# A change to a kernel

A Trainium2 kernel in Tile. Each change is traced through the code before it is run; then its result is given, and at the end why.

## The inputs

From the reference program:

~~~python
D_MODEL = 1024
BATCH = 1
SEQ = 1024
DEPTH = 1
CHUNK = 64
Q_BLOCK = 128
FOX_HEADS = 8
FOX_HEAD_DIM = 64
FOX_WIDTH = FOX_HEADS * FOX_HEAD_DIM
DIFF_HEADS = 4
DIFF_HEAD_DIM = 64
DIFF_V_DIM = 2 * DIFF_HEAD_DIM
DIFF_WIDTH = DIFF_HEADS * DIFF_V_DIM
N_BRANCH = 2
IN_COLS = 3 * FOX_WIDTH + FOX_HEADS + 3 * DIFF_WIDTH + N_BRANCH * D_MODEL
N_GROUPS = 4
EXPERTS_PER_GROUP = 8
N_EXPERTS = N_GROUPS * EXPERTS_PER_GROUP
TOP_K_EXPERT = 2
D_EXPERT = D_MODEL // 2
MOE_BLOCK = 128
EPS = 1e-6
kernel_name = "fox_diffattn_hiermoe_hybrid_block"
_drawn_inputs = setup_inputs
def setup_inputs(seed: int = 0) -> dict:
    key = jax.random.key(seed)
    ks = jax.random.split(key, 24)
    n = jax.random.normal
    f = jnp.float32
    L = DEPTH
    return {
        "x": n(ks[0], (BATCH, SEQ, D_MODEL), f),
        "g_mix": 1.0 + 0.01 * n(ks[1], (L, D_MODEL), f),
        "w_in": n(ks[2], (L, D_MODEL, IN_COLS), f) * D_MODEL ** -0.5,
        "b_fgate": 1.0 + 0.5 * n(ks[3], (L, FOX_HEADS), f),
        "b_gate": 0.1 * n(ks[4], (L, N_BRANCH * D_MODEL), f),
        "lam_q1": 0.1 * n(ks[5], (L, DIFF_HEAD_DIM), f),
        "lam_k1": 0.1 * n(ks[6], (L, DIFF_HEAD_DIM), f),
        "lam_q2": 0.1 * n(ks[7], (L, DIFF_HEAD_DIM), f),
        "lam_k2": 0.1 * n(ks[8], (L, DIFF_HEAD_DIM), f),
        "g_subln": 1.0 + 0.01 * n(ks[9], (L, DIFF_V_DIM), f),
        "w_pa": n(ks[10], (L, FOX_WIDTH, D_MODEL), f) * FOX_WIDTH ** -0.5,
        "w_pb": n(ks[11], (L, DIFF_WIDTH, D_MODEL), f) * DIFF_WIDTH ** -0.5,
        "w_o": n(ks[12], (L, D_MODEL, D_MODEL), f) * D_MODEL ** -0.5,
        "g_moe": 1.0 + 0.01 * n(ks[13], (L, D_MODEL), f),
        "w_group": n(ks[14], (L, D_MODEL, N_GROUPS), f) * D_MODEL ** -0.5,
        "b_group": 0.01 * n(ks[15], (L, N_GROUPS), f),
        "w_expert": n(ks[16], (L, D_MODEL, N_EXPERTS), f) * D_MODEL ** -0.5,
        "b_expert": 0.01 * n(ks[17], (L, N_GROUPS, EXPERTS_PER_GROUP), f),
        "w1": n(ks[18], (L, N_EXPERTS, D_MODEL, D_EXPERT), f) * D_MODEL ** -0.5,
        "w3": n(ks[19], (L, N_EXPERTS, D_MODEL, D_EXPERT), f) * D_MODEL ** -0.5,
        "w2": n(ks[20], (L, N_EXPERTS, D_EXPERT, D_MODEL), f) * D_EXPERT ** -0.5,
        "g_final": 1.0 + 0.01 * n(ks[21], (D_MODEL,), f),
    }
def setup_inputs(seed=0):
    import zlib
    import numpy as np
    out = dict(_drawn_inputs(seed))
    spreads = {}
    factors = {'g_mix': 2.918,
     'lam_q1': 8.0,
     'g_subln': 4.982,
     'g_moe': 2.984,
     'b_group': 8.0,
     'b_expert': 5.699,
     'g_final': 5.491}
    for name, (base, spread) in spreads.items():
        noise = np.random.default_rng([zlib.crc32(name.encode()), seed]).standard_normal(out[name].shape)
        drawn = base * np.exp(spread * noise) if base else spread * noise
        out[name] = __import__('jax').numpy.asarray(drawn.astype(out[name].dtype))
    for name, factor in factors.items():
        out[name] = (out[name] * factor).astype(out[name].dtype)
    return out
~~~

## The kernel

This version passes the check below. Parts that the changes do not touch are left out, as marked.

~~~python
import math
from contextlib import ExitStack
import concourse.bass as bass
import concourse.tile as tile
from concourse import mybir
from concourse._compat import with_exitstack
F32 = mybir.dt.float32
F32R = mybir.dt.float32r
BF16 = mybir.dt.bfloat16
I32 = mybir.dt.int32
AF = mybir.ActivationFunctionType
OP = mybir.AluOpType
AX = mybir.AxisListType
PSUM = bass.MemoryType.PSUM
S = 1024
D = 1024
NT = S // 128
KC = D // 128
FOX_H = 8
DIFF_H = 4
N_EXP = 32
N_GRP = 4
PER_GRP = 8
D_EXP = 512
EPS = 1e-6
NEG = -1e30
# ... lines 27 to 33 stand in the diff
def split(nc, hi, lo, src, scale=None):
    if scale is None:
        nc.scalar.activation(hi, src, AF.Copy)
        nc.vector.tensor_tensor(lo, src, f32(hi), op=OP.subtract)
    else:
        nc.scalar.activation(hi, src, AF.Copy, scale=scale)
        nc.vector.scalar_tensor_tensor(lo, src, scale, f32(hi), op0=OP.mult, op1=OP.subtract)
class Block:
    def __init__(self, ctx, tc, a):
        self.ctx, self.tc, self.nc, self.a = ctx, tc, tc.nc, a
        self.dbg = {}
    def pool(self, st, name, bufs=1, **kw):
        return st.enter_context(self.tc.tile_pool(name=name, bufs=bufs, reuse_waits="tile", **kw))
    def dram(self, name, shape, dt):
        return self.tc.dram_tile(shape, dt, name=name)
    def constants(self):
# ... lines 50 to 53 left out
        self.ident = c.tile([128, 128], F32, name="ident")
        nc.vector.tensor_scalar(self.ident, jp, 0.0, None, op0=OP.is_equal)
# ... lines 56 to 59 left out
        self.before = c.tile([128, 128], BF16, name="before")
        nc.vector.tensor_scalar(self.before, jp, 0.0, None, op0=OP.is_gt)
# ... lines 62 to 79 left out
        for i in range(2):
            nc.vector.scalar_tensor_tensor(lt[:, 2 * i], lt[:, 2 * i], 1.0, lt[:, 2 * i + 1],
                                           op0=OP.mult, op1=OP.mult, accum_out=ls[:, i:i + 1])
# ... lines 83 to 86 left out
    def bcast(self, ap, n=128):
        ap = ap if len(ap.shape) == 1 else ap.rearrange(
            " ".join("abcd"[:len(ap.shape)]) + " -> (" + " ".join("abcd"[:len(ap.shape)]) + ")")
        return bass.AP(tensor=ap.tensor, offset=ap.offset, ap=[[0, n], [1, ap.shape[0]]])
    def rstd(self, pool, ss, n, tag):
        nc = self.nc
        m = pool.tile([128, 1], F32, name=tag + "m")
        nc.vector.tensor_scalar(m, ss, 1.0 / n, EPS, op0=OP.mult, op1=OP.add)
        r = pool.tile([128, 1], F32, name=tag + "r")
        nc.gpsimd.tensor_tensor(r, m, self.mhalf[:, 0:1], op=OP.pow)
# ... lines 97 to 105 stand in the diff
        with ExitStack() as st:
            wp = self.pool(st, "wv", 2)
            xp = self.pool(st, "xs", 2)
            gp = self.pool(st, "gm", 1)
            pp = self.pool(st, "pz1", 2, space=PSUM)
            gm = gp.tile([128, D], F32, name="gm")
            W = {}
            def load_w(c):
                c0, w = ((C_FV, 256), (C_FV + 256, 264), (C_DV, 256), (C_DV + 256, 256))[c]
                raw = wp.tile([128, KC, 264], F32, name="wraw")
                hi = wp.tile([128, KC, 264], F32R, name="whi")
                lo = wp.tile([128, KC, 264], F32R, name="wlo")
                src = a["w_in"][0].rearrange("(c p) n -> p c n", p=128)
                for k in range(0, KC, 4):
                    nc.sync.dma_start(raw[:, k:k + 4, :w], src[:, k:k + 4, c0:c0 + w])
                    split(nc, hi[:, k:k + 4, :w], lo[:, k:k + 4, :w], raw[:, k:k + 4, :w])
                W[c] = hi, lo, w
            def norm(t):
                xt = xp.tile([128, D], F32, name="xt")
# ... lines 125 to 128 left out
                ss = xp.tile([128, 1], F32, name="ss")
# ... lines 130 to 133 left out
                    ps = pp.tile([128, 4, 128], F32, name="pt")
# ... lines 135 to 138 left out
            def values(c, t):
                hi, lo, w = W[c]
                ps = pp.tile([128, 264], F32, name="pv")
                tk = slice(t * 128, (t + 1) * 128)
# ... lines 143 to 146 left out
                nh, dv = (4, 64) if c < 2 else (2, 128)
                vs = xp.tile([128, 512], F32R, name="vs", bufs=3)
                v = vs.rearrange("p (h s d) -> p h s d", h=nh, s=2)
                src = ps[:, :256].rearrange("p (h d) -> p h d", h=nh)
# ... lines 151 to 167 left out
    def stage_forget(self):
        nc = self.nc
        self.fscr = self.dram("fscr", [FOX_H, S], F32)
        with ExitStack() as st:
            p = self.pool(st, "fg")
            pp = self.pool(st, "pfg", space=PSUM)
# ... lines 174 to 189 left out
            nc.vector.tensor_scalar(tri, ji, 0.0, None, op0=OP.is_ge)
            ps = pp.tile([64, S], F32, name="pf")
            for hb in range(2):
                js = [j for j in range(NT) if j * 128 < (hb + 1) * 512]
                for j in js:
                    k0 = max(hb * 512, j * 128)
                    nc.tensor.matmul(ps[:, k0:(hb + 1) * 512], st_[:, j], tri[:, k0 - j * 128:(hb + 1) * 512 - j * 128],
                                     start=(j == 0), stop=(j == js[-1]))
            t1 = p.tile([8, S], F32, name="t1")
            nc.scalar.activation(t1, ps[32:40], AF.Copy)
            nc.vector.scalar_tensor_tensor(t1, ps[0:8], -1.0, t1, op0=OP.mult, op1=OP.subtract)
            nc.sync.dma_start(self.fscr, t1)
    def z2_setup(self, st):
        self.qscr_f = self.dram("qscr_f", [FOX_H, 128, S], F32)
        self.kscr_f = self.dram("kscr_f", [FOX_H, 128, S], F32)
# ... lines 205 to 213 stand in the diff
        raw = self.wzp.tile([128, KC, 128], F32, name="zraw")
        hi = self.wzp.tile([128, KC, 128], F32R, name="zhi")
        lo = self.wzp.tile([128, KC, 128], F32R, name="zlo")
        nc.sync.dma_start(raw, src[:, :, c0:c0 + 128])
        nc.scalar.activation(hi, raw, AF.Copy)
        nc.gpsimd.tensor_tensor(lo, raw, f32(hi), op=OP.subtract)
        for hb in range(2):
            tk = slice(hb * 512, (hb + 1) * 512)
            ps = self.ppz.tile([128, 512], F32, name="pz")
            for k in range(KC):
                nc.tensor.matmul(ps, hi[:, k], self.hT[0][:, k, tk], start=(k == 0), stop=False)
                nc.tensor.matmul(ps, hi[:, k], self.hT[1][:, k, tk], start=False, stop=False)
                nc.tensor.matmul(ps, lo[:, k], self.hT[0][:, k, tk], start=False, stop=(k == KC - 1))
            sh = self.szp.tile([128, 512], F32, name="sh")
# ... lines 228 to 230 left out
            else:
                sl = self.szp.tile([128, 512], F32, name="sl")
# ... lines 233 to 240 left out
    def z2_gates(self):
        for j in range(16):
            self.z2_chunk(C_G + 128 * j, "g", self.gscr, j)
    def att_setup(self, st):
        nc = self.nc
        self.oscr = [self.dram(f"oscr{s}", [D, S], F32) for s in range(2)]
# ... lines 247 to 249 left out
        self.vp = self.pool(st, "v", 3)
        self.tp = self.pool(st, "te", 4)
        self.ptp = self.pool(st, "PT", 3)
        self.sp = self.pool(st, "small", 8)
# ... lines 254 to 260 stand in the diff
        n = (i + 1) * 128
        t = self.tp.tile([128, S], F32, name="te")
        nm = None
        for c0 in range(0, n, 512):
            w = min(512, max(256, n - c0))
            v = min(512, n - c0)
            ps = self.pps.tile([128, 512], F32, name="ps")
# ... lines 268 to 272 left out
            m = self.sp.tile([128, 1], F32, name="nm")
            nc.vector.tensor_tensor_reduce(out=t[:, c0:c0 + v], in0=ps[:, :v], in1=bias[:, c0:c0 + v], scale=-1.0,
                                           scalar=3.0e38 if nm is None else nm, op0=OP.add, op1=OP.min, accum_out=m)
# ... lines 276 to 289 left out
            ps = self.ppt.tile([128, 4, 128], F32, name="pt")
# ... lines 291 to 310 left out
    def store_o(self, row, m, hb, o32):
        nc = self.nc
        hi = self.op.tile([128, 512], F32R, name="ohi")
        lo = self.op.tile([128, 512], F32R, name="olo")
# ... lines 315 to 317 left out
    def fox_head(self, h):
# ... lines 319 to 322 left out
        V = None
        for hb in range(2):
            Q, Qx = self.load_q(self.qscr_f, h, hb)
            if V is None:
                V = self.vp.tile([128, NT, 128], F32R, name="v")
                nc.sync.dma_start(f32(V), self.vscr_f.rearrange("(b p) h d -> p b h d", p=128)[:, :, h])
            po = self.ppo.tile([128, 512], F32, name="po")
# ... lines 330 to 341 left out
            pr = self.ppt.tile([128, 512], F32, name="pt")
# ... lines 343 to 363 left out
    def diff_head(self, h):
# ... lines 365 to 368 left out
        V = None
        for hb in range(2):
            Q = [self.load_q(self.qscr_d, 2 * h + c, hb) for c in range(2)]
            if V is None:
                V = []
                for s in range(2):
                    V.append(self.vp.tile([128, NT, 128], F32R, name="v"))
                    nc.sync.dma_start(f32(V[s]), self.vscr_d.rearrange("(b p) h d -> p b h d", p=128)
                                      [:, :, h, s * 128:(s + 1) * 128])
            po = self.ppo.tile([128, 512], F32, name="po")
# ... lines 379 to 395 left out
            sq = self.op.tile([128, 512], F32, name="sq", bufs=1)
            nc.scalar.activation(sq, po, AF.Square)
            pr = self.ppt.tile([128, 512], F32, name="pt")
            for b in range(4):
                nc.tensor.matmul(pr[:, b:b + 1], sq[:, b * 128:(b + 1) * 128], self.ones1, start=True, stop=True)
            ms = self.sp.tile([128, 4], F32, name="ms")
            nc.vector.scalar_tensor_tensor(ms, pr[:, 0:4], 1.0 / 128, rsum, op0=OP.mult, op1=OP.add)
            rc = self.sp.tile([128, 4], F32, name="rc")
            nc.gpsimd.tensor_tensor(rc, ms, self.mhalf[:, 0:4], op=OP.pow)
            pr2 = self.ppt.tile([128, 512], F32, name="pt")
            self.row_bcast(pr2, rc, 128)
            rb = self.op.tile([128, 512], F32, name="rb", bufs=1)
            nc.scalar.activation(rb, pr2, AF.Copy)
# ... lines 409 to 508 stand in the diff
        nc.sync.dma_start(self.tbl.rearrange("(e s) c -> e (s c)", e=N_EXP), flat)
        nc.sync.dma_start(self.tbl_o.rearrange("(e s) c -> e (s c)", e=N_OVF), flat[:N_OVF])
        self.io32 = p.tile([128, 32], F32, name="io32")
        nc.gpsimd.iota(self.io32, pattern=[[1, 32]], base=0, channel_multiplier=0, allow_small_or_imprecise_dtypes=True)
        self.tok2 = p.tile([128, NT, 2], F32, name="tok2")
        nc.gpsimd.iota(self.tok2, pattern=[[128, NT], [S, 2]], base=0, channel_multiplier=1,
                       allow_small_or_imprecise_dtypes=True)
        self.pos = p.tile([128, NT, 2], F32, name="pos")
        self.eid = p.tile([128, NT, 2], F32, name="eid")
        self.rec = p.tile([128, NT, 2, 2], F32, name="rec")
        self.prev = p.tile([128, NT + 1, 32], BF16, name="prev")
# ... lines 520 to 525 stand in the diff
        nc.vector.reduce_max(mx, x, axis=AX.X)
        c = p.tile([128, 32], F32, name=tag + "c")
        nc.vector.tensor_scalar(c[:, :n], x, mx, -1000.0, op0=OP.is_equal, op1=OP.mult)
        nc.vector.tensor_add(c[:, :n], c[:, :n], self.io32[:, :n])
        mi = p.tile([128, 1], F32, name=tag + "i")
        nc.vector.tensor_reduce(mi, c[:, :n], axis=AX.X, op=OP.min)
        return mx, mi, c
    def route_tile(self, t, lg):
        nc, p = self.nc, self.rwork
        gl, el = lg[:, 0:4], lg[:, 4:36]
        gm, gi, gc = self.first_max(p, gl, 4, "g")
        ngm = p.tile([128, 1], F32, name="ngm")
        nc.vector.tensor_scalar(ngm, gm, -1.0, None, op0=OP.mult)
# ... lines 539 to 548 left out
        for k in range(2):
# ... lines 550 to 552 left out
            nc.vector.tensor_scalar(self.eid[:, t, k:k + 1], mi, 1000.0, None, op0=OP.add)
            v.append(mx)
            oh.append(o)
            if k == 0:
                x2 = p.tile([128, 32], F32, name="em2")
                nc.vector.scalar_tensor_tensor(x2, o, NEG, x, op0=OP.mult, op1=OP.add)
                x = x2
        nv = p.tile([128, 1], F32, name="nv")
        nc.vector.tensor_scalar(nv, v[0], -1.0, None, op0=OP.mult)
        e2 = p.tile([128, 1], F32, name="e2")
        nc.scalar.activation(e2, v[1], AF.Exp, bias=nv)
        den = p.tile([128, 1], F32, name="den")
        nc.vector.scalar_tensor_tensor(den, e2, 1.0, gs, op0=OP.add, op1=OP.mult)
        nc.vector.reciprocal(self.rec[:, t, 0, 1:2], den)
# ... lines 567 to 573 stand in the diff
        for k in range(2):
            j = p.tile([128, 32], F32, name="junk")
# ... lines 576 to 605 stand in the diff
        ps = pp.tile([128, 32], F32, name="psl")
        nc.tensor.matmul(ps, self.onesb, self.prev[:, NT], start=True, stop=True)
# ... lines 608 to 616 stand in the diff
            nc.vector.tensor_copy(nx[:, :s], inc[:, :s])
            nc.vector.tensor_add(nx[:, s:], inc[:, s:], inc[:, :32 - s])
# ... lines 619 to 625 stand in the diff
            nc.vector.tensor_scalar(j1, inc[0:1], float(b), None, op0=OP.is_le)
# ... lines 627 to 715 stand in the diff
                nc.tensor.matmul(ps, GT[1][:, k], hi[:, j, nn], start=False, stop=(k == 3))
            nc.scalar.activation(y[:, nn], ps, AF.Copy, scale=wt)
# ... lines 718 to 798 stand in the diff
        with ExitStack() as st:
            self.z2_setup(st)
            self.diff_bias()
# ... lines 802 to 805 left out
            for h in range(FOX_H):
                self.fox_head(h)
            self.z2_qk(C_DQ, C_DK, self.qscr_d, self.kscr_d)
# ... lines 809 to 821 stand in the diff
_INS = ['x', 'g_mix', 'w_in', 'b_fgate', 'b_gate', 'lam_q1', 'lam_k1', 'lam_q2', 'lam_k2', 'g_subln',
        'w_pa', 'w_pb', 'w_o', 'g_moe', 'w_group', 'b_group', 'w_expert', 'b_expert', 'w1', 'w3', 'w2', 'g_final']
def kernel(**inputs):
# ... lines 825 to 831 left out
    for name in _INS:
        v = _np.ascontiguousarray(inputs[name])
        arrays[f"in_{name}_dram"] = v
        args[name] = nc.dram_tensor(f"in_{name}_dram", v.shape, _mybir.dt.from_np(v.dtype), kind="ExternalInput").ap()
# ... lines 836 to 840 left out
~~~

## The check

Each version is built for the chip and then run in the instruction-level simulator with its race detector on. The run must end, and the outputs must be finite and agree with the reference within bounds. A version can fail by a data race, a semaphore race, a deadlock, NaN or inf, wrong values, a read of memory that it has not written, or a refusal by the build. The simulator fills memory that was never written with NaN and refuses most reads of bytes that still belong to an earlier tile. Tile gives a tile its slot at its first write; tiles of one tag take their slots in the order in which the code first writes them, while other ready work may be reordered; a deadlock over slots is found when the kernel is built.

## Change 1, to the kernel above

~~~diff
--- before.py
+++ after.py
@@ -27,7 +27,8 @@
 LAM_INIT = 0.8 - 0.6 * math.exp(0.0)
 C_FQ, C_FK, C_FV, C_FF = 0, 512, 1024, 1536
 C_DQ, C_DK, C_DV, C_G = 1544, 2056, 2568, 3080
-N_OVF = 15
+CAP = 96
+N_OVF = 21
 PAD_ID = 4096.0
 def f32(ap):
     return ap.bitcast(F32)
@@ -97,9 +98,6 @@
         return r
     def stage_z1(self):
         nc, a = self.nc, self.a
-        hp = self.hpool = ExitStack()
-        p = self.pool(hp, "ht", side="right")
-        self.hT = [p.tile([128, KC, S], F32R, name=f"ht{i}") for i in range(2)]
         self.vscr_f = self.dram("vscr_f", [S, FOX_H, 128], F32)
         self.vscr_d = self.dram("vscr_d", [S, DIFF_H, 256], F32)
         self.ffall = self.cst.tile([128, NT, FOX_H], F32, name="ffall")
@@ -205,9 +203,11 @@
         self.qscr_d = self.dram("qscr_d", [2 * DIFF_H, 128, S], F32)
         self.kscr_d = self.dram("kscr_d", [2 * DIFF_H, 128, S], F32)
         self.gscr = self.dram("gscr", [2 * D, S], F32)
-        self.wzp = self.pool(st, "wz", 2)
-        self.szp = self.pool(st, "sz", 2)
-        self.ppz = self.pool(st, "pz2", 1, space=PSUM)
+        p = self.pool(st, "ht", side="right")
+        self.hT = [p.tile([128, KC, S], F32R, name=f"ht{i}") for i in range(2)]
+        self.wzp = self.pool(st, "wz", 2, side="right")
+        self.szp = self.pool(st, "sz", 2, side="right")
+        self.ppz = self.pool(st, "pz2", 2, space=PSUM)
     def z2_chunk(self, c0, kind, scr, j):
         nc = self.nc
         src = self.a["w_in"][0].rearrange("(c p) n -> p c n", p=128)
@@ -254,7 +254,7 @@
         self.op = self.pool(st, "oo", 2)
         self.pps = self.pool(st, "ps", 3, space=PSUM)
         self.ppt = self.pool(st, "pt", 2, space=PSUM)
-        self.ppo = self.pool(st, "po", 2, space=PSUM)
+        self.ppo = self.pool(st, "po", 1, space=PSUM)
     def scores(self, Q, Qx, K, i, bias, mask):
         nc = self.nc
         qs = slice(i % 4 * 128, (i % 4 + 1) * 128)
@@ -409,100 +409,106 @@
             t = self.op.tile([128, 512], F32, name="ot", bufs=1)
             nc.vector.scalar_tensor_tensor(t, po, self.gsub, rb, op0=OP.mult, op1=OP.mult)
             self.store_o(512 + h * 128, 128, hb, t)
-    def stage_proj(self):
+    def proj_setup(self, sa, sb):
         nc, a = self.nc, self.a
         self.x2 = self.dram("x2", [S, D], F32)
         self.h2 = self.dram("h2", [S, D], F32)
-        with ExitStack() as st:
-            cp = self.pool(st, "pc", 1)
-            wp = self.pool(st, "wp", 2)
-            yp = self.pool(st, "yp", 1)
-            op = self.pool(st, "op", 1)
-            tp = self.pool(st, "tpp", 2)
-            xp = self.pool(st, "xp", 2)
-            pp = self.pool(st, "ppj", 2, space=PSUM)
-            gmoe = cp.tile([128, D], F32, name="gmoe")
-            nc.sync.dma_start(gmoe, self.bcast(a["g_moe"]))
-            wr = cp.tile([128, KC, N_GRP + N_EXP], F32, name="wr")
-            nc.sync.dma_start(wr[:, :, 0:N_GRP], a["w_group"][0].rearrange("(c p) n -> p c n", p=128))
-            nc.sync.dma_start(wr[:, :, N_GRP:], a["w_expert"][0].rearrange("(c p) n -> p c n", p=128))
-            br = cp.tile([128, N_GRP + N_EXP], F32, name="br")
-            nc.sync.dma_start(br[:, 0:N_GRP], self.bcast(a["b_group"]))
-            nc.sync.dma_start(br[:, N_GRP:], self.bcast(a["b_expert"]))
-            wo = [cp.tile([128, KC, D], F32R, name=f"wo{s}") for s in range(2)]
-            def load_wo(j):
-                raw = wp.tile([128, KC, 128], F32, name="praw")
-                n = slice(j * 128, (j + 1) * 128)
-                nc.sync.dma_start(raw, a["w_o"][0].rearrange("(c p) n -> p c n", p=128)[:, :, n])
-                split(nc, wo[0][:, :, n], wo[1][:, :, n], raw)
-            for hb in range(2):
-                tk = slice(hb * 512, (hb + 1) * 512)
-                O = [op.tile([128, KC, 512], F32R, name=f"o{s}") for s in range(2)]
-                for br_ in range(2):
-                    for s in range(2):
-                        nc.sync.dma_start(f32(O[s][:, 4 * br_:4 * br_ + 4]),
-                                          self.oscr[s].rearrange("(c p) t -> p c t", p=128)[:, 4 * br_:4 * br_ + 4, tk])
-                Y = [yp.tile([128, KC, 512], F32R, name=f"y{s}") for s in range(2)]
-                for j in range(KC):
-                    n = slice(j * 128, (j + 1) * 128)
-                    raw = wp.tile([128, KC, 128], F32, name="praw")
-                    hi = wp.tile([128, KC, 128], F32R, name="phi")
-                    lo = wp.tile([128, KC, 128], F32R, name="plo")
-                    nc.sync.dma_start(raw[:, 0:4], a["w_pa"][0].rearrange("(c p) n -> p c n", p=128)[:, :, n])
-                    nc.sync.dma_start(raw[:, 4:8], a["w_pb"][0].rearrange("(c p) n -> p c n", p=128)[:, :, n])
-                    split(nc, hi, lo, raw)
-                    g = tp.tile([128, 2, 512], F32, name="g")
-                    for b in range(2):
-                        nc.sync.dma_start(g[:, b], self.gscr[b * D + j * 128:b * D + (j + 1) * 128, tk])
-                    for b in range(2):
-                        ps = pp.tile([128, 512], F32, name="pab")
-                        for k in range(4 * b, 4 * b + 4):
-                            nc.tensor.matmul(ps, hi[:, k], O[0][:, k], start=(k == 4 * b), stop=False)
-                            nc.tensor.matmul(ps, hi[:, k], O[1][:, k], start=False, stop=False)
-                            nc.tensor.matmul(ps, lo[:, k], O[0][:, k], start=False, stop=(k == 4 * b + 3))
-                        nc.vector.tensor_mul(g[:, b], ps, g[:, b])
-                    nc.vector.tensor_add(g[:, 0], g[:, 0], g[:, 1])
-                    split(nc, Y[0][:, j], Y[1][:, j], g[:, 0])
-                    if hb == 0:
-                        load_wo(j)
-                for t in range(4 * hb, 4 * hb + 4):
-                    q = slice((t % 4) * 128, (t % 4 + 1) * 128)
-                    rows = slice(t * 128, (t + 1) * 128)
-                    xt = xp.tile([128, D], F32, name="x2t")
-                    nc.sync.dma_start(xt, a["x"][0, rows])
-                    for nh in range(2):
-                        n = slice(nh * 512, (nh + 1) * 512)
-                        ps = pp.tile([128, 512], F32, name="pyo")
-                        for k in range(KC):
-                            nc.tensor.matmul(ps, Y[0][:, k, q], wo[0][:, k, n], start=(k == 0), stop=False)
-                            nc.tensor.matmul(ps, Y[0][:, k, q], wo[1][:, k, n], start=False, stop=False)
-                            nc.tensor.matmul(ps, Y[1][:, k, q], wo[0][:, k, n], start=False, stop=(k == KC - 1))
-                        nc.vector.tensor_add(xt[:, n], ps, xt[:, n])
-                    nc.sync.dma_start(self.x2[rows], xt)
-                    h = xp.tile([128, D], F32, name="h2t")
-                    ss = xp.tile([128, 1], F32, name="ss2")
-                    nc.scalar.activation(h, xt, AF.Square, accum_out=ss)
-                    r = self.rstd(xp, ss, D, "r2")
-                    nc.vector.scalar_tensor_tensor(h, xt, r, gmoe, op0=OP.mult, op1=OP.mult)
-                    nc.sync.dma_start(self.h2[rows], h)
-                    hT = xp.tile([128, KC, 128], F32, name="h2T", bufs=1)
-                    for k in range(0, KC, 4):
-                        pt = pp.tile([128, 4, 128], F32, name="pht", bufs=2)
-                        for j in range(4):
-                            nc.tensor.transpose(pt[:, j], h[:, (k + j) * 128:(k + j + 1) * 128], self.ident)
-                        nc.scalar.activation(hT[:, k:k + 4], pt, AF.Copy)
-                    pl = pp.tile([128, N_GRP + N_EXP], F32, name="pl", bufs=1)
-                    for k in range(KC):
-                        nc.tensor.matmul(pl, hT[:, k], wr[:, k], start=(k == 0), stop=(k == KC - 1))
-                    lg = xp.tile([128, N_GRP + N_EXP], F32, name="lg")
-                    nc.vector.tensor_add(lg, pl, br)
-                    self.route_tile(t, lg)
+        self.opp = self.pool(sa, "op", 1)
+        self.wpp = self.pool(sa, "wp", 2)
+        self.tpp = self.pool(sa, "tpp", 2)
+        self.rpsum = self.pool(sb, "ppt", 1, space=PSUM)
+        self.ppj = self.pool(sb, "ppj", 2, space=PSUM)
+        wop = self.pool(sb, "wo", 1, side="right")
+        self.wo = [wop.tile([128, KC, D], F32R, name=f"wo{s}") for s in range(2)]
+        self.yp = self.pool(sb, "yp", 1, side="right")
+        self.rwork = self.pool(sb, "rw", 2, side="right")
+        cp = self.pool(sb, "pc", 1, side="right")
+        self.xpp = self.pool(sb, "xp", 2, side="right")
+        self.gmoe = cp.tile([128, D], F32, name="gmoe")
+        nc.sync.dma_start(self.gmoe, self.bcast(a["g_moe"]))
+        wr = self.wroute = cp.tile([128, KC, N_GRP + N_EXP], F32, name="wr")
+        nc.sync.dma_start(wr[:, :, 0:N_GRP], a["w_group"][0].rearrange("(c p) n -> p c n", p=128))
+        nc.sync.dma_start(wr[:, :, N_GRP:], a["w_expert"][0].rearrange("(c p) n -> p c n", p=128))
+        br = self.broute = cp.tile([128, N_GRP + N_EXP], F32, name="br")
+        nc.sync.dma_start(br[:, 0:N_GRP], self.bcast(a["b_group"]))
+        nc.sync.dma_start(br[:, N_GRP:], self.bcast(a["b_expert"]))
+    def load_wo(self, j):
+        nc = self.nc
+        raw = self.wpp.tile([128, KC, 128], F32, name="praw")
+        n = slice(j * 128, (j + 1) * 128)
+        nc.sync.dma_start(raw, self.a["w_o"][0].rearrange("(c p) n -> p c n", p=128)[:, :, n])
+        split(nc, self.wo[0][:, :, n], self.wo[1][:, :, n], raw)
+    def branches(self, hb):
+        nc, a = self.nc, self.a
+        tk = slice(hb * 512, (hb + 1) * 512)
+        O = [self.opp.tile([128, KC, 512], F32R, name=f"o{s}") for s in range(2)]
+        for br_ in range(2):
+            for s in range(2):
+                nc.sync.dma_start(f32(O[s][:, 4 * br_:4 * br_ + 4]),
+                                  self.oscr[s].rearrange("(c p) t -> p c t", p=128)[:, 4 * br_:4 * br_ + 4, tk])
+        Y = self.Y = [self.yp.tile([128, KC, 512], F32R, name=f"y{s}") for s in range(2)]
+        for j in range(KC):
+            n = slice(j * 128, (j + 1) * 128)
+            raw = self.wpp.tile([128, KC, 128], F32, name="praw")
+            hi = self.wpp.tile([128, KC, 128], F32R, name="phi")
+            lo = self.wpp.tile([128, KC, 128], F32R, name="plo")
+            nc.sync.dma_start(raw[:, 0:4], a["w_pa"][0].rearrange("(c p) n -> p c n", p=128)[:, :, n])
+            nc.sync.dma_start(raw[:, 4:8], a["w_pb"][0].rearrange("(c p) n -> p c n", p=128)[:, :, n])
+            split(nc, hi, lo, raw)
+            g = self.tpp.tile([128, 2, 512], F32, name="g")
+            for b in range(2):
+                nc.sync.dma_start(g[:, b], self.gscr[b * D + j * 128:b * D + (j + 1) * 128, tk])
+            for b in range(2):
+                ps = self.ppj.tile([128, 512], F32, name="pab")
+                for k in range(4 * b, 4 * b + 4):
+                    nc.tensor.matmul(ps, hi[:, k], O[0][:, k], start=(k == 4 * b), stop=False)
+                    nc.tensor.matmul(ps, hi[:, k], O[1][:, k], start=False, stop=False)
+                    nc.tensor.matmul(ps, lo[:, k], O[0][:, k], start=False, stop=(k == 4 * b + 3))
+                nc.vector.tensor_mul(g[:, b], ps, g[:, b])
+            nc.vector.tensor_add(g[:, 0], g[:, 0], g[:, 1])
+            split(nc, Y[0][:, j], Y[1][:, j], g[:, 0])
+            if hb == 0:
+                self.load_wo(j)
+    def out_proj(self, t):
+        nc, a = self.nc, self.a
+        Y, wo = self.Y, self.wo
+        q = slice((t % 4) * 128, (t % 4 + 1) * 128)
+        rows = slice(t * 128, (t + 1) * 128)
+        xt = self.xpp.tile([128, D], F32, name="x2t")
+        nc.sync.dma_start(xt, a["x"][0, rows])
+        for nh in range(2):
+            n = slice(nh * 512, (nh + 1) * 512)
+            ps = self.ppj.tile([128, 512], F32, name="pyo")
+            for k in range(KC):
+                nc.tensor.matmul(ps, Y[0][:, k, q], wo[0][:, k, n], start=(k == 0), stop=False)
+                nc.tensor.matmul(ps, Y[0][:, k, q], wo[1][:, k, n], start=False, stop=False)
+                nc.tensor.matmul(ps, Y[1][:, k, q], wo[0][:, k, n], start=False, stop=(k == KC - 1))
+            nc.vector.tensor_add(xt[:, n], ps, xt[:, n])
+        nc.sync.dma_start(self.x2[rows], xt)
+        h = self.xpp.tile([128, D], F32, name="h2t")
+        ss = self.xpp.tile([128, 1], F32, name="ss2")
+        nc.scalar.activation(h, xt, AF.Square, accum_out=ss)
+        r = self.rstd(self.xpp, ss, D, "r2")
+        nc.vector.scalar_tensor_tensor(h, xt, r, self.gmoe, op0=OP.mult, op1=OP.mult)
+        nc.sync.dma_start(self.h2[rows], h)
+        hT = self.xpp.tile([128, KC, 128], F32, name="h2T", bufs=1)
+        for k in range(0, KC, 4):
+            pt = self.ppj.tile([128, 4, 128], F32, name="pht")
+            for j in range(4):
+                nc.tensor.transpose(pt[:, j], h[:, (k + j) * 128:(k + j + 1) * 128], self.ident)
+            nc.scalar.activation(hT[:, k:k + 4], pt, AF.Copy)
+        pl = self.rpsum.tile([128, N_GRP + N_EXP], F32, name="pl")
+        for k in range(KC):
+            nc.tensor.matmul(pl, hT[:, k], self.wroute[:, k], start=(k == 0), stop=(k == KC - 1))
+        lg = self.xpp.tile([128, N_GRP + N_EXP], F32, name="lg")
+        nc.vector.tensor_add(lg, pl, self.broute)
+        self.route_tile(t, lg)
     def route_setup(self):
         nc = self.nc
         p = self.rp = self.pool(self.ctx, "route")
-        self.tbl = self.dram("tbl", [N_EXP * 128, 2], F32)
-        self.tbl_o = self.dram("tbl_o", [N_OVF * 128, 2], F32)
-        fill = p.tile([32, 128, 2], F32, name="fill")
+        self.tbl = self.dram("tbl", [N_EXP * CAP, 2], F32)
+        self.tbl_o = self.dram("tbl_o", [N_OVF * CAP, 2], F32)
+        fill = p.tile([32, CAP, 2], F32, name="fill")
         nc.vector.memset(fill[:, :, 0], PAD_ID)
         nc.vector.memset(fill[:, :, 1], 0.0)
         flat = fill.rearrange("p a b -> p (a b)")
@@ -520,6 +526,8 @@
         nc.vector.memset(self.prev[:, 0], 0.0)
         for k in range(2):
             nc.vector.tensor_copy(self.rec[:, :, k, 0], self.tok2[:, :, k])
+        self.gfin = p.tile([128, D], F32, name="gfin")
+        nc.sync.dma_start(self.gfin, self.bcast(self.a["g_final"]))
     def first_max(self, p, x, n, tag):
         nc = self.nc
         mx = p.tile([128, 1], F32, name=tag + "x")
@@ -567,7 +575,7 @@
         nc.vector.tensor_mul(self.rec[:, t, 1, 1:2], self.rec[:, t, 0, 1:2], e2)
         sel = p.tile([128, 32], BF16, name="sel")
         nc.vector.tensor_add(sel, oh[0], oh[1])
-        pp = self.rpsum.tile([128, 32], F32, name="pl")
+        pp = self.rpsum.tile([128, 32], F32, name="pp")
         nc.tensor.matmul(pp, self.before, sel, start=True, stop=False)
         nc.tensor.matmul(pp, self.onesb, self.prev[:, t], start=False, stop=True)
         nc.vector.tensor_add(self.prev[:, t + 1], self.prev[:, t], sel)
@@ -576,30 +584,30 @@
             nc.vector.scalar_tensor_tensor(j, pp, 1.0, oh[k], op0=OP.mult, op1=OP.mult,
                                            accum_out=self.pos[:, t, k:k + 1])
         sl = p.tile([128, 2], F32, name="sl")
-        nc.vector.scalar_tensor_tensor(sl, self.eid[:, t], 128.0, self.pos[:, t], op0=OP.mult, op1=OP.add)
+        nc.vector.scalar_tensor_tensor(sl, self.eid[:, t], float(CAP), self.pos[:, t], op0=OP.mult, op1=OP.add)
         ov = p.tile([128, 2], F32, name="ov")
-        nc.vector.tensor_scalar(ov, self.pos[:, t], 128.0, 1.0e6, op0=OP.is_ge, op1=OP.mult)
+        nc.vector.tensor_scalar(ov, self.pos[:, t], float(CAP), 1.0e6, op0=OP.is_ge, op1=OP.mult)
         si = p.tile([128, 2], I32, name="si")
         nc.vector.tensor_add(si, sl, ov)
         for k in range(2):
             nc.gpsimd.indirect_dma_start(out=self.tbl, out_offset=bass.IndirectOffsetOnAxis(ap=si[:, k:k + 1], axis=0),
                                          in_=self.rec[:, t, k], in_offset=None,
-                                         bounds_check=N_EXP * 128 - 1, oob_is_err=False)
+                                         bounds_check=N_EXP * CAP - 1, oob_is_err=False)
     def slots(self, p, pp, tbl, ne, tag):
         nc = self.nc
-        raw = p.tile([32, 128, 2], F32, name=tag + "raw")
+        raw = p.tile([32, CAP, 2], F32, name=tag + "raw")
         nc.sync.dma_start(raw[:ne].rearrange("p a b -> p (a b)"), tbl.rearrange("(e s) c -> e (s c)", e=ne))
         ps = pp.tile([128, 2, 32], F32, name="psl")
         for c in range(2):
-            nc.tensor.transpose(ps[:, c, :ne], raw[:ne, :, c], self.ident[:ne, :ne])
-        yi = p.tile([128, 32], I32, name=tag + "y")
-        nc.vector.tensor_copy(yi[:, :ne], ps[:, 0, :ne])
-        gi = p.tile([128, 32], I32, name=tag + "g")
-        fi = p.tile([128, 32], F32, name=tag + "f")
-        nc.vector.tensor_scalar(fi[:, :ne], ps[:, 0, :ne], float(S), -float(S), op0=OP.is_ge, op1=OP.mult)
-        nc.vector.tensor_add(gi[:, :ne], ps[:, 0, :ne], fi[:, :ne])
-        w = p.tile([128, 32], F32, name=tag + "w")
-        nc.vector.tensor_copy(w[:, :ne], ps[:, 1, :ne])
+            nc.tensor.transpose(ps[:CAP, c, :ne], raw[:ne, :, c], self.ident[:ne, :ne])
+        yi = p.tile([CAP, 32], I32, name=tag + "y")
+        nc.vector.tensor_copy(yi[:, :ne], ps[:CAP, 0, :ne])
+        gi = p.tile([CAP, 32], I32, name=tag + "g")
+        fi = p.tile([CAP, 32], F32, name=tag + "f")
+        nc.vector.tensor_scalar(fi[:, :ne], ps[:CAP, 0, :ne], float(S), -float(S), op0=OP.is_ge, op1=OP.mult)
+        nc.vector.tensor_add(gi[:, :ne], ps[:CAP, 0, :ne], fi[:, :ne])
+        w = p.tile([CAP, 32], F32, name=tag + "w")
+        nc.vector.tensor_copy(w[:, :ne], ps[:CAP, 1, :ne])
         return gi, yi, w
     def overflow_slots(self, p, pp):
         nc = self.nc
@@ -608,9 +616,9 @@
         cnt = p.tile([128, 32], F32, name="cnt")
         nc.vector.tensor_copy(cnt, ps)
         nb = p.tile([128, 32], F32, name="nb")
-        nc.vector.tensor_scalar(nb, cnt, 128.0, None, op0=OP.is_gt)
-        for m in range(2, 8):
-            nc.vector.scalar_tensor_tensor(nb, cnt, 128.0 * m, nb, op0=OP.is_gt, op1=OP.add)
+        nc.vector.tensor_scalar(nb, cnt, float(CAP), None, op0=OP.is_gt)
+        for m in range(2, (S - 1) // CAP + 1):
+            nc.vector.scalar_tensor_tensor(nb, cnt, float(CAP * m), nb, op0=OP.is_gt, op1=OP.add)
         inc = nb
         for s in (1, 2, 4, 8, 16):
             nx = p.tile([128, 32], F32, name=f"inc{s}")
@@ -619,7 +627,7 @@
             inc = nx
         ob = p.tile([128, 32], F32, name="ob")
         nc.vector.tensor_sub(ob, inc, nb)
-        bl = p.tile([1, 16], F32, name="bl")
+        bl = p.tile([1, N_OVF + 1], F32, name="bl")
         j = p.tile([128, 32], F32, name="oj")
         j1 = p.tile([1, 32], F32, name="oj1")
         for b in range(N_OVF):
@@ -627,89 +635,87 @@
             nc.vector.reduce_sum(bl[:, b:b + 1], j1, axis=AX.X)
         nc.vector.tensor_scalar(bl[:, :N_OVF], bl[:, :N_OVF], float(N_EXP - 1), None, op0=OP.min)
         nc.vector.tensor_copy(bl[:, N_OVF:], inc[0:1, 31:32])
-        self.blk = p.tile([1, 16], I32, name="blk")
+        self.blk = p.tile([1, N_OVF + 1], I32, name="blk")
         nc.vector.tensor_copy(self.blk, bl)
         oo = p.tile([128, NT, 2], F32, name="oo_")
         for t in range(NT):
             for k in range(2):
                 nc.vector.scalar_tensor_tensor(j, self.io32, self.eid[:, t, k:k + 1], ob, op0=OP.is_equal, op1=OP.mult,
                                                accum_out=oo[:, t, k:k + 1])
-        nc.vector.scalar_tensor_tensor(oo, oo, 128.0, self.pos, op0=OP.mult, op1=OP.add)
+        nc.vector.scalar_tensor_tensor(oo, oo, float(CAP), self.pos, op0=OP.mult, op1=OP.add)
         big = p.tile([128, NT, 2], F32, name="big")
-        nc.vector.tensor_scalar(big, self.pos, 128.0, 1.0e6, op0=OP.is_lt, op1=OP.mult)
+        nc.vector.tensor_scalar(big, self.pos, float(CAP), 1.0e6, op0=OP.is_lt, op1=OP.mult)
         nc.vector.tensor_add(oo, oo, big)
         oi = p.tile([128, NT, 2], I32, name="oi")
-        nc.vector.tensor_scalar(oi, oo, -128.0, None, op0=OP.add)
+        nc.vector.tensor_scalar(oi, oo, -float(CAP), None, op0=OP.add)
+        return oi
+    def overflow_scatter(self, oi):
+        nc = self.nc
         for t in range(NT):
             for k in range(2):
                 nc.gpsimd.indirect_dma_start(
                     out=self.tbl_o, out_offset=bass.IndirectOffsetOnAxis(ap=oi[:, t, k:k + 1], axis=0),
-                    in_=self.rec[:, t, k], in_offset=None, bounds_check=N_OVF * 128 - 1, oob_is_err=False)
-    def expert_weights(self, e):
-        nc, a = self.nc, self.a
-        out = []
-        for wi, n in enumerate(("w1", "w3", "w2")):
-            src = a[n][0, e].rearrange("(c p) n -> p c n", p=128)
-            for s in range(2):
-                shape = [128, 4, D_EXP] if wi < 2 else [128, 2, D]
-                kc = shape[1]
-                raw = self.wr.tile(shape, F32, name="mraw")
-                nc.sync.dma_start(raw, src[:, s * kc:(s + 1) * kc])
-                hi = self.wh.tile(shape, F32R, name="mhi")
-                lo = self.wh.tile(shape, F32R, name="mlo")
-                out.append((raw, hi, lo))
-        return out
-    def expert_split(self, w, i):
-        nc = self.nc
-        raw, hi, lo = w[i]
+                    in_=self.rec[:, t, k], in_offset=None, bounds_check=N_OVF * CAP - 1, oob_is_err=False)
+    def expert_piece(self, e, i):
+        wi, s = divmod(i, 2)
+        shape = [128, 4, D_EXP] if wi < 2 else [128, 2, D]
+        raw = self.wr.tile([128, 2 * D], F32, name="mraw").rearrange("p (k n) -> p k n", k=shape[1])
+        src = self.a[("w1", "w3", "w2")[wi]][0, e].rearrange("(c p) n -> p c n", p=128)
+        self.nc.sync.dma_start(raw, src[:, s * shape[1]:(s + 1) * shape[1]])
+        return raw, shape
+    def expert_split(self, raw, shape, i):
+        nc = self.nc
+        hi = self.wh.tile(shape, F32R, name="mhi")
+        lo = self.wh.tile(shape, F32R, name="mlo")
         nc.scalar.activation(hi, raw, AF.Copy)
         if i % 3 == 2:
             nc.gpsimd.tensor_tensor(lo, raw, f32(hi), op=OP.subtract)
         else:
             nc.vector.tensor_tensor(lo, raw, f32(hi), op=OP.subtract)
+        return hi, lo
     def expert_gather(self, X, gi):
         self.nc.gpsimd.indirect_dma_start(out=X, out_offset=None, in_=self.h2,
                                           in_offset=bass.IndirectOffsetOnAxis(ap=gi, axis=0),
                                           bounds_check=S - 1, oob_is_err=False)
     def expert_x(self, X):
         nc = self.nc
-        XT = [self.xp.tile([128, KC, 128], F32R, name=f"XT{s}") for s in range(2)]
+        XT = [self.xp.tile([128, KC, CAP], F32R, name=f"XT{s}") for s in range(2)]
         for k in range(0, KC, 4):
-            pt = self.pt.tile([128, 4, 128], F32, name="mpt")
+            pt = self.pt.tile([128, 4, CAP], F32, name="mpt")
             for j in range(4):
-                nc.tensor.transpose(pt[:, j], X[:, (k + j) * 128:(k + j + 1) * 128], self.ident)
+                nc.tensor.transpose(pt[:, j], X[:, (k + j) * 128:(k + j + 1) * 128], self.ident[:CAP, :CAP])
             split(nc, XT[0][:, k:k + 4], XT[1][:, k:k + 4], pt)
         return XT
     def expert_up(self, XT, w):
         nc = self.nc
         ab = []
         for m in range(2):
-            ps = self.pab.tile([128, D_EXP], F32, name=f"m{m}")
+            ps = self.pab.tile([CAP, D_EXP], F32, name=f"m{m}")
             for s in range(2):
-                _, hi, lo = w[2 * m + s]
+                hi, lo = w[2 * m + s]
                 for j in range(4):
                     k = 4 * s + j
                     nc.tensor.matmul(ps, XT[0][:, k], hi[:, j], start=(k == 0), stop=False)
                     nc.tensor.matmul(ps, XT[0][:, k], lo[:, j], start=False, stop=False)
                     nc.tensor.matmul(ps, XT[1][:, k], hi[:, j], start=False, stop=(k == KC - 1))
             ab.append(ps)
-        g = self.xp.tile([128, D_EXP], F32, name="mg")
+        g = self.xp.tile([CAP, D_EXP], F32, name="mg")
         nc.scalar.activation(g, ab[0], AF.Silu)
         nc.vector.tensor_mul(g, ab[1], g)
         return g
     def expert_down(self, g, w, wt, yi):
         nc = self.nc
-        GT = [self.xp.tile([128, 4, 128], F32R, name=f"GT{s}") for s in range(2)]
-        pt = self.pt.tile([128, 4, 128], F32, name="mpt")
+        GT = [self.xp.tile([128, 4, CAP], F32R, name=f"GT{s}") for s in range(2)]
+        pt = self.pt.tile([128, 4, CAP], F32, name="mpt")
         for j in range(4):
-            nc.tensor.transpose(pt[:, j], g[:, j * 128:(j + 1) * 128], self.ident)
+            nc.tensor.transpose(pt[:, j], g[:, j * 128:(j + 1) * 128], self.ident[:CAP, :CAP])
         split(nc, GT[0], GT[1], pt)
-        y = self.xp.tile([128, D], F32, name="my")
+        y = self.xp.tile([CAP, D], F32, name="my")
         for n in range(2):
-            ps = self.py.tile([128, 512], F32, name="mpy")
+            ps = self.py.tile([CAP, 512], F32, name="mpy")
             nn = slice(n * 512, (n + 1) * 512)
             for k in range(4):
-                _, hi, lo = w[4 + k // 2]
+                hi, lo = w[4 + k // 2]
                 j = k % 2
                 nc.tensor.matmul(ps, GT[0][:, k], hi[:, j, nn], start=(k == 0), stop=False)
                 nc.tensor.matmul(ps, GT[0][:, k], lo[:, j, nn], start=False, stop=False)
@@ -718,81 +724,92 @@
         nc.gpsimd.indirect_dma_start(out=self.ys, out_offset=bass.IndirectOffsetOnAxis(ap=yi, axis=0),
                                      in_=y, in_offset=None, bounds_check=2 * S - 1, oob_is_err=False)
     def moe_pools(self, st, deep):
-        self.wr = self.pool(st, "mwr", 8 if deep else 2)
         self.wh = self.pool(st, "mwh", 5 if deep else 6)
         self.xp = self.pool(st, "mx", 2 if deep else 1)
         self.pt = self.pool(st, "mpt", 2, space=PSUM)
         self.pab = self.pool(st, "mpab", 1, space=PSUM)
         self.py = self.pool(st, "mpy", 2, space=PSUM)
-    def stage_moe(self):
-        nc, tc, a = self.nc, self.tc, self.a
+    def moe_prefetch(self, st):
+        self.wr = self.pool(st, "mwr", 8)
+        self.pieces = {(e, i): self.expert_piece(e, i) for e, i in [(0, i) for i in range(6)] + [(1, 0), (1, 1)]}
+    def stage_moe(self, st):
+        nc, a = self.nc, self.a
         self.ys = self.dram("ys", [2 * S, D], F32)
         XB = 3
-        sp = self.pool(self.ctx, "moe")
-        X = [sp.tile([128, D], F32, name=f"X{i}") for i in range(XB)]
+        p = self.pool(st, "moe")
+        X = [p.tile([CAP, D], F32, name=f"X{i}") for i in range(XB)]
         for i in range(XB):
             nc.gpsimd.memset(X[i], 0.0)
-        with ExitStack() as st:
-            psl = self.pool(st, "psl", 1, space=PSUM)
-            self.moe_pools(st, True)
-            gi, yi, wt = self.slots(sp, psl, self.tbl, N_EXP, "s")
-            W, XT, G = {}, {}, {}
-            W[0] = self.expert_weights(0)
-            for e in range(XB - 1):
-                self.expert_gather(X[e], gi[:, e:e + 1])
-            for e in range(N_EXP):
-                if e + 1 < N_EXP:
-                    W[e + 1] = self.expert_weights(e + 1)
-                XT = self.expert_x(X[e % XB])
-                if e + XB - 1 < N_EXP:
-                    n = e + XB - 1
-                    self.expert_gather(X[n % XB], gi[:, n:n + 1])
+        psl = self.pool(st, "psl", 1, space=PSUM)
+        self.moe_pools(st, True)
+        gi, yi, wt = self.slots(p, psl, self.tbl, N_EXP, "s")
+        for e in range(XB - 1):
+            self.expert_gather(X[e], gi[:, e:e + 1])
+        for e in range(N_EXP):
+            if e + 1 < N_EXP:
                 for i in range(6):
-                    self.expert_split(W[e], i)
-                g = self.expert_up(XT, W[e])
-                self.expert_down(g, W[e], wt[:, e:e + 1], yi[:, e:e + 1])
-            self.overflow_slots(sp, psl)
-        with ExitStack() as st:
+                    if (e + 1, i) not in self.pieces:
+                        self.pieces[e + 1, i] = self.expert_piece(e + 1, i)
+            XT = self.expert_x(X[e % XB])
+            if e + XB - 1 < N_EXP:
+                n = e + XB - 1
+                self.expert_gather(X[n % XB], gi[:, n:n + 1])
+            w = [self.expert_split(*self.pieces.pop((e, i)), i) for i in range(6)]
+            g = self.expert_up(XT, w)
+            self.expert_down(g, w, wt[:, e:e + 1], yi[:, e:e + 1])
+        self.oslots = self.overflow_slots(self.rp, psl)
+        self.final(lambda: self.wr.tile([128, 2 * D], F32, name="mraw"))
+    def overflow(self):
+        nc, tc = self.nc, self.tc
+        n = nc.values_load(self.blk[0:1, N_OVF:N_OVF + 1], min_val=0, max_val=N_OVF)
+        with tc.If(n > 0), ExitStack() as st:
+            self.overflow_scatter(self.oslots)
+            self.wr = self.pool(st, "owr", 2)
             self.moe_pools(st, False)
-            n = nc.values_load(self.blk[0:1, N_OVF:N_OVF + 1], min_val=0, max_val=N_OVF)
+            X = self.xp.tile([CAP, D], F32, name="oX")
             with tc.For_i(0, n) as i:
-                rec = self.xp.tile([128, 2], F32, name="orec")
-                nc.sync.dma_start(rec, self.tbl_o[bass.ds(i * 128, 128)])
-                gy = self.xp.tile([128, 2], I32, name="ogy")
-                fi = self.xp.tile([128, 1], F32, name="ofi")
+                nc.gpsimd.memset(X, 0.0)
+                rec = self.xp.tile([CAP, 2], F32, name="orec")
+                nc.sync.dma_start(rec, self.tbl_o[bass.ds(i * CAP, CAP)])
+                gy = self.xp.tile([CAP, 2], I32, name="ogy")
+                fi = self.xp.tile([CAP, 1], F32, name="ofi")
                 nc.vector.tensor_scalar(fi, rec[:, 0:1], float(S), -float(S), op0=OP.is_ge, op1=OP.mult)
                 nc.vector.tensor_add(gy[:, 0:1], rec[:, 0:1], fi)
                 nc.vector.tensor_copy(gy[:, 1:2], rec[:, 0:1])
-                self.expert_gather(X[0], gy[:, 0:1])
+                self.expert_gather(X, gy[:, 0:1])
                 e = nc.values_load(self.blk[0:1, bass.ds(i, 1)], engines=[mybir.EngineType.SP],
                                    min_val=0, max_val=N_EXP - 1)
-                w = self.expert_weights(e)
-                XT = self.expert_x(X[0])
-                for j in range(6):
-                    self.expert_split(w, j)
+                w = [self.expert_split(*self.expert_piece(e, j), j) for j in range(6)]
+                XT = self.expert_x(X)
                 g = self.expert_up(XT, w)
                 self.expert_down(g, w, rec[:, 1:2], gy[:, 1:2])
-    def stage_final(self):
+            p = self.pool(st, "ofin", 5)
+            self.final(lambda: p.tile([128, 2 * D], F32, name="ofin"))
+    def final(self, tile):
         nc, a = self.nc, self.a
-        with ExitStack() as st:
-            p = self.pool(st, "fin", 3)
-            gp = self.pool(st, "fing", 1)
-            gf = gp.tile([128, D], F32, name="gf")
-            nc.sync.dma_start(gf, self.bcast(a["g_final"]))
-            for t in range(NT):
-                rows = slice(t * 128, (t + 1) * 128)
-                xt = p.tile([128, D], F32, name="fx")
-                nc.sync.dma_start(xt, self.x2[rows])
-                y = [p.tile([128, D], F32, name=f"fy{k}") for k in range(2)]
-                for k in range(2):
-                    nc.sync.dma_start(y[k], self.ys[k * S + t * 128:k * S + (t + 1) * 128])
-                nc.vector.tensor_add(y[0], y[0], y[1])
-                nc.vector.tensor_add(xt, xt, y[0])
-                ss = p.tile([128, 1], F32, name="ssf")
-                nc.scalar.activation(y[1], xt, AF.Square, accum_out=ss)
-                r = self.rstd(p, ss, D, "rf")
-                nc.vector.scalar_tensor_tensor(y[0], xt, r, gf, op0=OP.mult, op1=OP.mult)
-                nc.sync.dma_start(a["out"][0, rows], y[0])
+        gf = self.gfin
+        X2 = []
+        for t in range(0, NT, 2):
+            x = tile()
+            nc.sync.dma_start(x.rearrange("p (t d) -> p t d", t=2),
+                              self.x2[t * 128:(t + 2) * 128].rearrange("(t p) d -> p t d", p=128))
+            X2 += [x[:, :D], x[:, D:]]
+            if len(X2) == 4:
+                self.final_tiles(X2, t - 2, tile)
+                X2 = []
+    def final_tiles(self, X2, t0, tile):
+        nc, a = self.nc, self.a
+        for j, xt in enumerate(X2):
+            t = t0 + j
+            y = tile().rearrange("p (k d) -> p k d", k=2)
+            nc.sync.dma_start(y, self.ys.rearrange("(k t) d -> t k d", k=2)[t * 128:(t + 1) * 128])
+            nc.vector.tensor_add(xt, xt, y[:, 0])
+            nc.vector.tensor_add(xt, xt, y[:, 1])
+            ss = self.rp.tile([128, 1], F32, name="ssf", bufs=2)
+            nc.scalar.activation(y[:, 0], xt, AF.Square, accum_out=ss)
+            r = self.rstd(self.rp, ss, D, "rf")
+            nc.vector.scalar_tensor_tensor(y[:, 1], xt, r, self.gfin, op0=OP.mult, op1=OP.mult)
+            nc.sync.dma_start(a["out"][0, t * 128:(t + 1) * 128], y[:, 1])
     def run(self):
         self.constants()
         self.route_setup()
@@ -809,13 +826,19 @@
             for h in range(DIFF_H):
                 self.diff_head(h)
             self.z2_gates()
-            self.hpool.close()
-        with ExitStack() as st:
-            self.rwork = self.pool(st, "rw", 2)
-            self.rpsum = self.pool(st, "rps", 1, space=PSUM)
-            self.stage_proj()
-        self.stage_moe()
-        self.stage_final()
+        with ExitStack() as sm:
+            with ExitStack() as sb:
+                with ExitStack() as sa:
+                    self.proj_setup(sa, sb)
+                    self.branches(0)
+                    for t in range(4):
+                        self.out_proj(t)
+                    self.branches(1)
+                self.moe_prefetch(sm)
+                for t in range(4, 8):
+                    self.out_proj(t)
+            self.stage_moe(sm)
+        self.overflow()
 @with_exitstack
 def hybrid_block_kernel(ctx: ExitStack, tc: tile.TileContext, **a):
     Block(ctx, tc, a).run()
~~~

### Trace

1. Hunks in order.
   - Constants: `CAP = 96`, `N_OVF` 15 to 21.
   - `hT`: allocation moves from `stage_z1` to `z2_setup`. `wz` and `sz` go to the right side, `pz2` gets 2 banks, `po` 1.
   - `stage_proj` is split into `proj_setup`, `load_wo`, `branches` and `out_proj`. Left pools sit in `sa`; right pools and PSUM in `sb`.
   - Tables and `slots`: 128 rows become 96. `gfin` joins the route pool, and a PSUM tag `pp` is new.
   - `overflow_slots`: arithmetic by `CAP`; the scatter moves out.
   - Experts: `expert_piece` and `expert_split` replace `expert_weights`; tiles have 96 rows.
   - MoE: `moe_prefetch`, `final` on `mraw` slots, and overflow under `tc.If`.

2. Is `self.hT` assigned before its use? The hunk ending at old line 798 ends with `self.route_setup()`. Lines 799 to 801 are the `with`, `z2_setup` and `diff_bias`, so `stage_z1` can only be called from 802 on. `hT` therefore exists when z1 fills it. Those call lines are left out.

3. PSUM in attention: `pz2` 2, `ps` 3, `pt` 2, `po` 1 make 8 banks. One `po` is made per `hb`. With one slot, the second half waits for the first half's readers (`sq`, `t`), and none of the printed readers needs the second half. That costs time only.

4. Projection PSUM: `rpsum` has tags `pl` and `pp` at 1 buffer, 2 banks. `ppj` has `pab`, `pyo` and `pht` at 2, 6 banks. The total is 8, which fits.

5. Projection SBUF per partition. Left: `op` 32 KiB, `wp` 2 x 12 = 24, `tpp` 8, total 64. Right: `wo` 64, `yp` 32, `pc` about 5.3, `xp` about 20.5, `rw` a few KiB. That is about 189 KiB, plus route at about 8 with `gfin`. The constants are partly unseen, so the exact total cannot be formed; the printed ones (`ident`, `before`, `ffall`) are small against the roughly 208 KiB usable. Growth over the old stage is mainly `gfin`, 4 KiB.

6. Pool order: `sa` closes while `sb` is open, but `sa` is on the left and `sb` holds only right-side and PSUM pools. `moe_prefetch(sm)` then opens `mwr` on the left, 8 x 8 KiB = 64 KiB, exactly what `sa` freed. Could a prefetch land on live `o0` or `phi` bytes? `reuse_waits="tile"` makes each new tile wait for the old ones. Those readers belong to `branches(1)`, which needs `Y` slots from `out_proj(0..3)` and nothing later. There is no cycle.

7. `mraw` slots. Prefetch takes (0,0)..(0,5), (1,0), (1,1): eight. Trip e=0 adds (1,2)..(1,5), which wait for the splits of (0,0)..(0,3). Those splits need only their own loads and `mhi` and `mlo` slots. Middle trip e=15: all six pieces of 16 are requested, while the pieces of 15 are drained by splits. e=31 requests none and pops the last six, so every key popped exists.

8. `mwh` has 5 buffers, while `w = [self.expert_split(...) for i in range(6)]` makes six `mhi` before `expert_up`. Is that a deadlock? The sixth first write waits for `w[0]`'s release. That comes from the m=0 matmuls, which need `XT`, `w[0]` and the freed bank `m0`, not `w[5]`. `expert_x` is emitted before the splits, and the preceding Silu that frees `m0` is earlier on ScalarE. PE proceeds, the slot is freed, and the sixth split runs.

9. Shapes at 96. X is [96,1024]; a transpose takes [96,128] with `self.ident[:CAP, :CAP]` into `pt[:, j]` of [128,96]. The tile is 1536 bytes, inside one 2 KiB bank. `ps` of [96,512] is a full bank. `g` gives [128,96] blocks into `GT`; `my` is [96,1024], with `wt` and `yi` 96 rows. In `slots`, [32,96] transposes to `ps[:CAP, c, :ne]`. Operands start at partition 0, and no GpSimd operation touches PSUM.

10. Piece indices: `divmod(i, 2)` gives w1, w1, w3, w3, w2, w2. `expert_up` uses `w[2 * m + s]`, `expert_down` `w[4 + k // 2]`. The rearranged views [128,4,512] and [128,2,1024] both hold 2048 elements. They match.

11. Overflow arithmetic. The loop `range(2, (S - 1) // CAP + 1)` gives m=2..10; 11 x 96 = 1056 exceeds 1024, so the count is complete. For 2048 assignments at most 21 extra blocks arise, equal to `N_OVF`. `bl` and `blk` have 22 columns, the last being the count. The main slot is `eid*96+pos`, pushed out of bounds when pos>=96; the overflow slot is `(ob-1)*96+pos`. These agree.

12. Lifetimes: `self.blk` and `oslots` come from `self.rp`, which lives in `ctx`, so reading them after `sm` closes is sound. `ssf` and the `rf` tiles live there too. Tag names in that pool do not clash.

13. MoE space: `mwr` 64, X 12, slot tables about 1.3, `mwh` 80, `mx` 2 x 15 = 30, near 187 KiB plus route. That is below the projection peak. PSUM: 1+2+2+2 = 7.

14. `final` in `stage_moe`: two x tiles and four y tiles per group from eight slots. t=2 calls with t0=0, t=6 with t0=4. The x halves match rows `(t p)`. The y tile reads `ys` rows t and t+1024 after all scatters; both are Tile DRAM tiles, so ordered. VectorE adds SBUF operands that all start at partition 0.

15. Can `final` read an unwritten `ys` row? It runs before `overflow()`. Any assignment with pos>=96 has not yet been written, so NaN would be read; the second `final` would only overwrite the output later. This hinges on the drawn loads. The mean load is 2048/32 = 64. Independent routing has a spread near 8 per expert, so 96 lies about four spreads out. `b_group` near 0.08 and `b_expert` near 0.057 are small against logits with spread near 3. Shared attention values correlate tokens and widen this somewhat. Overflow is possible but not the likely case; otherwise all 2048 rows are written.

16. Overflow body when n=0: it is skipped, but still built. `owr` 16, `mwh` 96, `mx` about 20 and `ofin` 40 KiB fit. `ofin` with 5 slots holds two x and three y; the fourth y waits for the first tiles to be done, so there is no cycle. `oX` is zeroed in each trip before the gather, so skipped rows are defined. `e` is loaded for SP, which issues the weight DMA.

17. Weighing: space, slots, shapes and indices close. The riskiest new access is the early read of `ys` in `final_tiles`, closed only if no expert exceeds 96, as `sl`/`ov` then write every row through `expert_down`. If it did not hold, NaN would appear on the way. Lesser risks are the unseen constants' space and the `If` construct. The forecast is a pass.

Verdict before the run: it passes the check (chance of passing: 75 in 100).

### Result

The version passed the check.

## Why change 1 passed

A near version deadlocked:

~~~text
DeadlockException: Deadlock detected!
Tile ofin_14916 (needed by I-14917, InstDMACopy from kernel.py::805) is waiting for a slot of tag 'ofin' (without tag= or offset=, a tile's tag is its name) of pool 'ofin' (bufs=2); all of that tag's slots are held by ofin_14912, ofin_14914.
If the tiles on a line above must be live at the same time, raise bufs= for their tag or give some of them another tag.
  line 860, in kernel: with _tile.TileContext(nc) as tc:
~~~

From that version to this one:

~~~diff
--- before.py
+++ after.py
@@ -784,5 +784,5 @@
                 g = self.expert_up(XT, w)
                 self.expert_down(g, w, rec[:, 1:2], gy[:, 1:2])
-            p = self.pool(st, "ofin", 2)
+            p = self.pool(st, "ofin", 5)
             self.final(lambda: p.tile([128, 2 * D], F32, name="ofin"))
     def final(self, tile):
~~~

The place most easily broken is the slot count of tag `ofin`, which the second `final` in `overflow` shares between its x and y tiles. `final` calls `tile()` twice before it calls `final_tiles`, because `len(X2) == 4` needs two tiles of two row blocks each. Both x tiles stay live until their rows are consumed inside `final_tiles`, where each row block first needs a y tile from the same tag. One group therefore needs two x slots plus at least one y slot: three.

The near version gave two. Its message shows that `ofin_14912` and `ofin_14914` hold both slots and `ofin_14916`, needed by a DMA, waits. Counted from the diff's line 784, line 805 is the `nc.sync.dma_start(y, ...)` in `final_tiles`, so these are the two x tiles and the first y tile. The x tiles are released only after work that needs that y tile, so the wait closes on itself.

`p = self.pool(st, "ofin", 5)` leaves three slots for y. The fourth y tile waits for the first x tile or an earlier y tile, whose readers need nothing later. In `stage_moe` the same `final` draws on `mraw` with 8 slots. The rule, that a tag's tiles share `bufs` slots, comes from the message. The `tc.If` body is built whatever n is, so a count of zero would not hide the fault. The near version gave no program, so nothing reached a chip.

The trace in hindsight. The forecast was right. Step 16 decided it: `ofin` with 5 slots holds two x and three y tiles, and the fourth y tile waits only on earlier work that needs nothing later. Step 14 covers the same pattern on 8 `mraw` slots. 

Step 15 rested on an estimate: mean load 64, spread near 8, so 96 is about four spreads away. The pass makes it likely that no expert exceeded 96, since the first `final` would otherwise read unwritten `ys` rows; no count is printed. Steps 2 and 5 rest partly on left-out lines; the pass settles space and the `hT` order. It does not show the overflow loop giving right values: likely not run.

To carry over. When one tile factory and one tag serve both tiles held across a group and tiles made while they are held, check that `bufs` is at least the held tiles plus one. Do so for every pool passed to that factory, also inside a conditional body that is rarely taken.
